# A change to a kernel

A Trainium2 kernel in raw Bass. Each change is traced through the code before it is run; then its result is given, and at the end why.

## The inputs

From the reference program:

~~~python
D_MODEL = 1024
BATCH = 1
SEQ = 512
DEPTH = 2
GRID_W = 64
CTX_LEN = 256
CHUNK = 128
A_GROUPS = 4
A_W = D_MODEL // 2
A_GROUP_DIM = A_W // A_GROUPS
B_HEAD_DIM = 64
B_W = D_MODEL // 2
B_HEADS = B_W // B_HEAD_DIM
WIN_H = 8
WIN_W = 16
MIX_IN = 2 * A_W + 3 * B_W
MIX_OUT = A_W + B_W
CONV_K = 31
CONV_W = D_MODEL
FFN = 4 * D_MODEL
N_EVEN = (DEPTH + 1) // 2
N_ODD = DEPTH // 2
EPS = 1e-6
NEG = -1e30
CHUNK_2 = 64
Q_BLOCK = 128
N_A_LAYERS = DEPTH // 2
N_B_LAYERS = DEPTH - N_A_LAYERS
HEAD_DIM = 64
FOX_HEADS = D_MODEL // HEAD_DIM
DIFF_HEADS = D_MODEL // (2 * HEAD_DIM)
DIFF_V_DIM = 2 * HEAD_DIM
D_FF = 2816
CONV_WIDTH = 3
ROPE_THETA = 10000.0
LN_EPS = 1e-5
RMS_EPS = 1e-5
DN_ALPHA = (2 * DEPTH) ** 0.25
DN_BETA = (8 * DEPTH) ** -0.25
_drawn_inputs = setup_inputs
def setup_inputs(seed=0):
    out = dict(first_inputs(seed))
    for name, value in second_inputs(seed + 1).items():
        if name != "x":
            out[name + "_2"] = value
    return out
def setup_inputs(seed=0):
    import zlib
    import numpy as np
    out = dict(_drawn_inputs(seed))
    spreads = {}
    factors = {'ctx': 83.264,
     'ln_v_g': 23.121,
     'b_sp': 10.768,
     'rpb': 64.0,
     'b_pw1': 8.0,
     'b_dw': 7.974,
     'ln_c_g': 5.343,
     'ln_c_b': 8.0,
     'b_pw2': 8.0,
     'b_lambda_2': 3.184,
     'b_subln_g_2': 83.556,
     'ffn_conv_b_2': 6.414,
     'c_ctx': 8.0}
    for name, (base, spread) in spreads.items():
        noise = np.random.default_rng([zlib.crc32(name.encode()), seed]).standard_normal(out[name].shape)
        drawn = base * np.exp(spread * noise) if base else spread * noise
        out[name] = __import__('jax').numpy.asarray(drawn.astype(out[name].dtype))
    for name, factor in factors.items():
        out[name] = (out[name] * factor).astype(out[name].dtype)
    return out
~~~

## The kernel

This version passes the check below. Parts that the changes do not touch are left out, as marked.

~~~python
import concourse.bass as bass
from concourse import mybir
from contextlib import ExitStack
F32 = mybir.dt.float32
F32R = mybir.dt.float32r
ALU = mybir.AluOpType
ACT = mybir.ActivationFunctionType
AX = mybir.AxisListType
ALPHA = (2 * 2) ** 0.25
NRAW = 4
NHL = 2
# ... lines 12 to 18 stand in the diff
]
VC = {}
_at = 0
for _n, _w in VEC_LAYOUT:
    VC[_n] = _at
# ... lines 24 to 26 left out
class Signal:
    sure = False
    def __init__(self, handle):
        self.h, self.n, self.at = handle, 0, {}
    def inc(self, *key, by=1):
        self.n += by
        self.at[key] = self.n
        return self.h, by
    def also(self, *key):
        self.at[key] = self.n
    def of(self, *key):
        return self.h, self.at[key] if Signal.sure else self.at.get(key, 0)
    def past(self, *key):
        return self.h, self.at.get(key, 0)
    def now(self):
        return self.h, self.n
# ... lines 43 to 45 left out
    def wait_ge(self, h, v):
        if self.had.get(id(h), 0) < v:
            self.e.wait_ge(h, v)
            self.had[id(h)] = v
class Counting:
    def then_inc(self, h, by):
        return self
    def wait_ge(self, h, v):
        return self
    def matmul(self, *a, **k):
        return self
# ... lines 57 to 59 left out
def program(nc, I, out):
    ctx = ExitStack()
    with ctx:
        base = [(nc.sbuf_base + 31) // 32 * 32]
        GATES = nc.dram_tensor("gates", (16, 512), F32, kind="Internal").ap()
        def at(name, shape, dt, off):
            return nc.alloc_sbuf_tensor_at(name, shape, dt, offset=off)
# ... lines 67 to 70 left out
        def sb(name, shape, dt=F32):
            n = 4
            for s in shape[1:]:
                n *= s
            return at(name, shape, dt, grab(n))
# ... lines 76 to 79 left out
        HHI = sb("HHI", [128, 8, 512], F32R)
        HLO = sb("HLO", [128, 8, 512], F32R)
        gofs = grab(32768)
        qofs = grab(16384)
        GHI = at("GHI", [128, 8, 512], F32R, gofs)
        GLO = at("GLO", [128, 8, 512], F32R, gofs + 16384)
        G1 = at("G1", [128, 8, 512], F32, gofs)
        G2 = at("G2", [128, 8, 512], F32, gofs + 16384)
        Q1 = at("Q1", [128, 8, 512], F32, qofs)
        CX = at("CX", [128, 8, 256], F32, gofs)
        HCHI = at("HCHI", [128, 8, 256], F32R, gofs + 8192)
# ... lines 91 to 97 stand in the diff
        IDT = sb("IDT", [128, 128])
        ONE = sb("ONE", [128, 128])
        SC = sb("SC", [128, 16])
        MOD = sb("MOD", [128, 96])
        MODC = sb("MODC", [128, 16])
        AB = sb("AB", [128, 64])
# ... lines 104 to 109 stand in the diff
        T = [at(f"T{i}", [128, 512], F32, sofs + 2048 * i)[:, :] for i in range(14)]
        S1, S2 = [at(f"S{i + 1}", [128, 512], F32, sofs + 2048 * (14 + i)) for i in range(2)]
        PS = [ctx.enter_context(nc.psum_tensor(f"PS{i}", [128, 512], F32)) for i in range(8)]
        def V(name, i=0, p=128):
            return VEC[0:p, VC[name] + i:VC[name] + i + 1]
        chunks, weights = [], []
        mods_behind = {}
        stage = {}
# ... lines 118 to 181 left out
        def signal(name):
            sigs[name] = Signal(ctx.enter_context(nc.semaphore(name)))
            return sigs[name]
        raw = [signal(f"raw{s}") for s in range(NRAW)]
        (l_vec, l_idt, l_x, l_mk, l_cx, l_lng, l_wsp, l_bsp, l_cm, l_rc, l_rs) = [
# ... lines 187 to 192 stand in the diff
            signal("p_" + n) for n in ("gemm", "stat", "spread", "mvec", "msum", "score", "trans", "pv", "conv", "row")]
        whi, aev, square, affine, ex, put, half_a, small_a, diag = [
            signal("a_" + n) for n in ("whi", "ev", "square", "affine", "exp", "put", "hi", "small", "diag")]
# ... lines 196 to 202 stand in the diff
        at_t = lambda name, shape, off: at(name, shape, F32, sofs + off)
        MK, KT, VT, UT, GT, QT = CM, Q1[:, 0:4, :], Q1[:, 4:8, :], G1[:, 0:4, :], G1[:, 4:8, :], G2[:, 0:4, :]
        AOH, AOL = [at(n, [128, 4, 512], F32R, o) for n, o in (("AOH", gofs + 16384), ("AOL", qofs))]
        LNG, WSP, BSP = T[10], T[11], T[12]
        ST6 = at_t("ST6", [128, 256], 19456)
        LA = [[T[0], T[1]], [T[2], T[3]]]
# ... lines 209 to 228 left out
            MIX_DONE[_b].append((_c, _key))
        BIAS = [(p, v, o) for p in range(4) for v in range(3) for o in range(2)]
        BIAS_AT = [[] for _ in range(17)]
# ... lines 232 to 243 stand in the diff
        SB = SM[:, 24:56]
        FOX_UNITS = []
# ... lines 246 to 282 left out
        for _n, (_i, _, _) in enumerate(weights):
# ... lines 284 to 286 left out
        def ready_all(sig, *key):
            return lambda k, half: [(sig, key + (k,))]
# ... lines 289 to 292 left out
        def src_of(hi, lo, ready, order=range(8)):
            return (lambda k: (hi[:, order[k], :], lo[:, order[k], :])), ready
# ... lines 295 to 297 left out
        def spec(mean, ecol, A, B, halves=True, keep=True, mods=None):
# ... lines 299 to 303 left out
        TR = {
# ... lines 305 to 310 left out
        SQ = [T[6], T[7], T[8], T[9]]
# ... lines 312 to 318 left out
        def tensor(pe):
            free = {b: [] for b in range(8)}
            rot, ring = [0], [GB]
            def next_bank():
                rot[0] += 1
                return ring[0][rot[0] % len(ring[0])]
            def opened(b):
                for s, key in free[b]:
                    pe.wait_ge(*s.of(*key))
# ... lines 328 to 338 left out
            def feat(*a, mid=None, at_k=None, **kw):
                for k in feat_steps(*a, **kw):
                    if k == at_k:
                        mid()
# ... lines 343 to 355 left out
            def lead(us, src, by, half=None, bs=None, mids=None):
                bs = bs or [next_bank() for _ in us]
                s0 = HALF[half].start if half is not None else 0
                w = 256 if half is not None else 512
                for k in range(8):
                    for b, (n, c0, M, key) in zip(bs, us):
                        if k == 0:
                            pe.wait_ge(*wlo.of(n))
                            if half != 1:
                                opened(b)
                        ins = three(PS[b][0:M, s0:s0 + w], n, c0, M, k, src, half, k == 7)
                    if mids and k in mids:
                        mids[k]()
                ins.then_inc(*gemm.inc("lead", us[0][3], half))
                for b, (n, c0, M, key) in zip(bs, us):
                    where[key] = b
                    gemm.also(*key)
                    gemm.also("w", n)
                    free[b] = [(by, key)]
                return bs
# ... lines 376 to 398 left out
            def ones_sum(o, x, start):
                return pe.e.matmul(o, x, ONE[:, 0:1], start=start, stop=True, skip_group_check=True)
# ... lines 401 to 405 left out
            def stats(tr, half):
# ... lines 407 to 418 left out
                sq = sq_tile(7, half)
# ... lines 420 to 455 left out
            def tail(tr, name, n0, src, pair, end=False, begun=False):
                if not begun:
                    if pair:
                        lead([(n0, 0, 128, (name, 0, None)), (n0, 128, 128, (name, 1, None))], src, dev)
                    else:
                        feat(n0, 0, src, (name, 0, None), dev)
                        feat(n0, 128, src, (name, 1, None), dev)
                    feat(n0 + 1, 0, src, (name, 2, None), dev)
                    feat(n0 + 1, 128, src, (name, 3, None), dev)
                for half in (0, 1):
                    for m in range(4, 8):
                        mid, at_k = None, None
                        if half and m == 4:
                            mid, at_k = lambda: stats(tr, 0), 3
                        if half and m == 6:
                            mid, at_k = lambda: spreads(tr, 0), 2
                        feat(n0 + m // 2, m % 2 * 128, src, (name, m, half), dev, half=half, mid=mid, at_k=at_k)
                    gemm.also("free", tr, half)
                if end:
                    stats(tr, 1)
# ... lines 476 to 662 left out
            def ffn(l, tr, after):
                n = stage["ffn%d" % l]
                h = src_of(HHI, HLO, ready_half(tr))
                for qd in range(4):
# ... lines 667 to 679 left out
                    if qd == 3:
                        tail(after, ("o", l), n, g, False)
# ... lines 682 to 684 left out
                gemm.also("gdone", l)
            ffn(0, "t0", "t1")
            n = stage["pw1"]
# ... lines 688 to 722 stand in the diff
            spread_out(7, 0, 12, 4).then_inc(*spread.inc("cv", "mean"))
            free[7] = [(centred, ("cv", 7, 0))]
            pe.wait_ge(*norm.of("cv", "y"))
# ... lines 726 to 732 stand in the diff
            head("t3", [(n, 0, 16, ("gate",))], [(n + 1, 128 * u, 128, ("fq", u)) for u in range(2)], h, dev, n + 2)
            for u in range(2):
                free[where["fq", u]] = [(aev if u else dev, ("fq", u))]
            for u in range(2):
                feat(n + 2, 128 * u, h, ("fk", u), aev if u else dev)
            ring[0] = (3, 4, 7)
            na = stage["aout"]
# ... lines 740 to 974 left out
        def scalar(act):
# ... lines 976 to 980 left out
            def ahead(n):
                if n + 1 < len(weights):
                    split(n + 1)
# ... lines 984 to 1000 left out
            def apply(tr, half, k):
                sp, sl = TR[tr], HALF[half]
# ... lines 1003 to 1023 left out
            def tail(tr, name, n, evac=None, begun=False):
                for m in range(4):
                    if m % 2 == 0 and not (begun and m == 0):
                        ahead(n + m // 2)
                    if evac:
                        evac(m, None)
                    feed(tr, m, None)
                ahead(n + 2)
                for m in range(4, 8):
                    if evac:
                        evac(m, 0)
                    feed(tr, m, 0)
                for m in range(4, 8):
                    if m == 6:
                        ahead(n + 3)
                    if m >= 6:
                        apply(tr, 0, 2 * m - 12)
                        apply(tr, 0, 2 * m - 11)
                    if evac:
                        evac(m, 1)
                    feed(tr, m, 1)
                for k in range(4, 8):
                    apply(tr, 0, k)
# ... lines 1047 to 1060 left out
            def full_apply(name, hi, A, B, N, func2=None, w=()):
                for k in range(8):
# ... lines 1063 to 1072 left out
                    act.e.activation(hi[:, k, :], T[k % 3][:, 0:N], ACT.Identity, scale=A(k), bias=B(k)).then_inc(
# ... lines 1074 to 1077 left out
            act.e.activation(S1[:, 0:256], CX[:, 0, :], ACT.Square).then_inc(*square.inc("cx", 0))
            for k in range(1, 8):
                act.wait_ge(*total.of(*(("cx", k - 4) if k > 4 else ("x0", k + 3))))
                act.e.activation(SQ[k % 4][:, 0:256], CX[:, k, :], ACT.Square).then_inc(*square.inc("cx", k))
# ... lines 1082 to 1095 left out
            def bias_of(n):
                p, v, o = BIAS[n]
                act.e.dma_start(BH[:, n % 8, :], I["rpb"][2 * p + o, v, :, :]).then_inc(*l_bh[n % 8].inc(n, by=16))
            act.wait_ge(*hlo.of("cx", 7))
            act.wait_ge(*total.of("cx", 7))
# ... lines 1101 to 1112 left out
            def a_put(i, o):
# ... lines 1114 to 1116 left out
                act.e.activation(PTA[i % 2][o], PS[(2, 3)[o]][:, :], ACT.Copy).then_inc(*put.inc("a", i, o))
            def a_high(p):
                act.wait_ge(*pv.of("a", 4 * p + 3))
                act.e.activation(by_columns(AOH[:, p, :], 16, True), by_columns(PS[6][:, :], 16), ACT.Copy).then_inc(*half_a.inc("ao", p))
# ... lines 1121 to 1133 left out
            for i in range(19):
# ... lines 1135 to 1156 left out
                if i >= 15:
# ... lines 1158 to 1160 left out
                    act.e.activation(HHI[:, g, :], UT[:, g, :], ACT.Copy).then_inc(*half_a.inc("a", g))
            tail("t0", "wout", stage["wout"], begun=True)
            def ffn(l, tr, after):
                n = stage["ffn%d" % l]
                for qd in range(4):
# ... lines 1166 to 1168 left out
                    for m in range(8):
# ... lines 1170 to 1172 left out
                        if q >= 3:
                            act.wait_ge(*ff.of("sq", l, q - 3))
                        copy((name, m), T[q % 3], name=("z", l, q))
                        aev.also(name, m)
                        act.wait_ge(*ff.of("sq", l, q))
                        if m == 0:
                            act.wait_ge(*gemm.past("gfree", l, qd))
                        act.e.activation(GHI[:, m, :], T[3 + q % 3], ACT.Copy).then_inc(*half_a.inc("g", l, q))
                    n += 4
                    if qd == 3:
                        tail(after, ("o", l), n)
                    else:
                        for c in range(4):
                            ahead(n + c)
# ... lines 1187 to 1235 stand in the diff
                    act.wait_ge(*hlo.of("cv", k - 3))
                act.e.activation(T[k % 3], T[3 + k % 3], ACT.Silu, scale=V("ln_c_g", k), bias=V("ln_c_b", k)).then_inc(
                    *affine.inc("cv", k, "x"))
                act.wait_ge(*affine.now())
                act.wait_ge(*gemm.of("glu", 7, 1))
                act.e.activation(HHI[:, k, :], T[k % 3], ACT.Copy).then_inc(*affine.inc("cv", k, "h"))
            def pw2_out(m, half):
                w, s = (512, 0) if half is None else (256, 0)
                q = m if half in (None, 0) else m + 4
                if q < 3:
                    act.wait_ge(*hlo.of("cv", 7))
                if q >= 3:
                    p = q - 3
                    act.wait_ge(*dev.of("x", "t2", *((p, None) if p < 4 else (p, 0) if p < 8 else (p - 4, 1))))
                if q == 0:
# ... lines 1251 to 1257 stand in the diff
            head("t3", n)
            act.wait_ge(*small_d.of("fmin"))
            act.e.activation(CTS[0:16, :], CTS[0:16, :], ACT.Exp).then_inc(*small_a.inc("fexp"))
            act.wait_ge(*small_a.now())
            act.e.activation(CTS[0:16, :], CTS[0:16, :], ACT.Ln, bias=1.0).then_inc(*small_a.inc("fln"))
            act.wait_ge(*gemm.of("gdone", 1))
            copy(("fq", 1), G1[:, 1, :], scale=-0.125)
# ... lines 1265 to 1267 left out
            def gates(p):
                for hh in (2 * p, 2 * p + 1):
                    if p >= 3:
                        act.wait_ge(*soft.of("b", 4 * p - 9, hh % 2, "add"))
                    act.e.dma_start(CKB[hh % 6], GATES[hh, :].partition_broadcast(128)).then_inc(*l_ck[hh % 6].inc(hh, by=16))
            act.wait_ge(*small_d.of("scan"))
            act.e.dma_start(GATES[:, :], CTS[0:16, :]).then_inc(*l_ck[6].inc(0, by=16))
            act.wait_ge(*l_ck[6].of(0))
            act.wait_ge(*hlo.of("t3", 7, 1))
# ... lines 1277 to 1283 left out
            def b_put(i, o):
# ... lines 1285 to 1289 left out
                act.e.activation(PTBS[o][:, 0:t + 1, t * 128:(t + 1) * 128], s, ACT.Copy).then_inc(*put.inc("b", i, o))
            for i in range(34):
# ... lines 1292 to 1299 left out
                if i % 4 == 1 and i >= 5:
                    p = i // 4 - 1
                    act.wait_ge(*pv.of("b", p))
                    act.e.activation(GHI[:, p, :], PS[6][:, :], ACT.Copy).then_inc(*half_a.inc("bo", p))
# ... lines 1304 to 1313 left out
            def cffn(l, tr, after):
                n = stage["cffn%d" % l]
                for gi, (g0, cnt) in enumerate(GRP):
                    for mm in range(cnt):
# ... lines 1318 to 1322 left out
                        for u in range(2):
                            q = 2 * m + u
                            if q >= 3:
                                act.wait_ge(*ff.of("c3", l, q - 3))
                            copy(("c", l, m, u), T[q % 3])
                        za = ZC[2 * m % 5]
                        act.wait_ge(*ff.of("c3", l, 2 * m))
                        act.e.activation(za, za, ACT.Silu).then_inc(*small_a.inc("silu", l, m))
                        act.wait_ge(*ff.of("prod", l, m))
                        if mm == 0:
                            act.wait_ge(*gemm.past("cfree", l, gi))
                        act.e.activation(GHI[:, mm, :], za, ACT.Copy).then_inc(*half_a.inc("c", l, m))
# ... lines 1335 to 1419 left out
        def vector(dve):
# ... lines 1421 to 1449 left out
            def ahead(n):
                modulate(n)
                if n + 1 < len(weights):
                    split(n + 1)
# ... lines 1454 to 1488 left out
                    dve.e.tensor_scalar(mu, PS[3][:, 4 + q0:6 + q0], 1.0 / 1024, None, ALU.mult).then_inc(*norm.inc(tr, half, "mean"))
                    dve.wait_ge(*norm.now())
                    dve.e.tensor_tensor(a2, mu, mu, ALU.mult).then_inc(*norm.inc(tr, half, "square"))
# ... lines 1492 to 1509 left out
                        dve.e.tensor_tensor(S1[:, :], X[:, 0, :], X[:, 1, :], ALU.add).then_inc(*total.inc(tr, "mean", 1))
# ... lines 1511 to 1513 left out
                        dve.e.tensor_tensor(S1[:, sl], S1[:, sl], X[:, m, sl], ALU.add).then_inc(*total.inc(tr, "mean", m, half))
# ... lines 1515 to 1525 left out
            def apply(tr, half, k):
                sp, b, sl = TR[tr], (4, 7)[half], HALF[half]
# ... lines 1528 to 1566 left out
            def tail(tr, name, n, upd, end=False, begun=False):
                def piece(m, half):
                    upd(m, half)
                    feed(tr, m, half)
                for m in range(4):
                    if m % 2 == 0 and not (begun and m == 0):
                        ahead(n + m // 2)
                    piece(m, None)
                ahead(n + 2)
                for m in range(4, 8):
                    piece(m, 0)
                stats(tr, 0)
                piece(4, 1)
                piece(5, 1)
                ahead(n + 3)
                for m in (6, 7):
                    apply(tr, 0, 2 * m - 12)
                    apply(tr, 0, 2 * m - 11)
                    piece(m, 1)
                if end:
                    stats(tr, 1)
                for k in range(4, 8):
                    apply(tr, 0, k)
# ... lines 1590 to 1675 left out
            def a_min(i, o):
# ... lines 1677 to 1680 left out
                dve.wait_ge(*bias.of(n_))
# ... lines 1682 to 1724 left out
            def g_low(g):
                dve.wait_ge(*half_a.of("a", g))
                dve.wait_ge(*gemm.of("win"))
                dve.e.tensor_tensor(HLO[:, g, :], UT[:, g, :], HHI[:, g, :], ALU.subtract).then_inc(*soft.inc("au", g))
# ... lines 1729 to 1757 left out
            def ffn(l, tr, after):
                n = stage["ffn%d" % l]
                for qd in range(4):
# ... lines 1761 to 1763 left out
                    for m in range(8):
# ... lines 1765 to 1770 left out
                        if q >= 3:
                            dve.wait_ge(*ff.of("g", l, (q - 3) // 8, (q - 3) % 8))
# ... lines 1773 to 1777 left out
                        dve.e.tensor_tensor(GLO[:, m, :], y, GHI[:, m, :], ALU.subtract).then_inc(*ff.inc("g", l, qd, m))
# ... lines 1779 to 1788 left out
                            dve.e.scalar_tensor_tensor(out=X[:, m, :], in0=PS[where[("o", l, qd), m]][:, :], scalar=mcol_of(l, 5)(m),
                                                       in1=X[:, m, :], op0=ALU.mult, op1=ALU.add).then_inc(*dev.inc(("o", l, qd), m))
# ... lines 1791 to 1837 stand in the diff
            dve.e.tensor_tensor(a2, mu, mu, ALU.mult).then_inc(*norm.inc("cv", "square"))
            dve.wait_ge(*norm.now())
            dve.e.scalar_tensor_tensor(out=v, in0=PS[3][:, 0:4], scalar=1.0 / 1024, in1=a2, op0=ALU.mult,
                                       op1=ALU.subtract).then_inc(*norm.inc("cv", "read"))
            dve.wait_ge(*norm.now())
            dve.e.tensor_scalar(v, v, EPS[0], None, ALU.add).then_inc(*norm.inc("cv", "eps"))
            newton(v, y, a2, ("cv",))
            def cv_low(k):
                dve.wait_ge(*affine.of("cv", k, "h"))
                dve.e.tensor_tensor(HLO[:, k, :], T[k % 3], HHI[:, k, :], ALU.subtract).then_inc(*hlo.inc("cv", k))
            for k in range(8):
                t = T[3 + k % 3]
                dve.wait_ge(*spread.of("cv", "mean"))
                if k >= 3:
                    dve.wait_ge(*affine.of("cv", k - 3, "x"))
                dve.e.tensor_tensor(t, CO[:, k, :], PS[7][:, :], ALU.subtract).then_inc(*centred.inc("cv", k, 0))
                dve.wait_ge(*centred.now())
                dve.wait_ge(*spread.of("cv"))
                dve.e.tensor_tensor(t, t, PS[4][:, :], ALU.mult).then_inc(*centred.inc("cv", k, 1))
# ... lines 1857 to 1860 left out
            dve.e.tensor_tensor(AB[:, 24:32], VEC[:, VC["b_pw2"]:VC["b_pw2"] + 8], MOD[:, 64:72], ALU.mult).then_inc(*ab.inc("gb"))
            def pw2_add(m, half):
                w = 512 if half is None else 256
                sl = slice(0, 512) if half is None else HALF[half]
                q = m if half in (None, 0) else m + 4
                dve.wait_ge(*aev.of("pw2z", m, half))
# ... lines 1867 to 1873 stand in the diff
            dve.wait_ge(*gemm.of("gate"))
            dve.wait_ge(*ff.of("g", 1, 3, 7))
            dve.e.tensor_scalar(LF[0:16, :], PS[where["gate",]][0:16, :], V("b_f", 0, 16), None, ALU.add).then_inc(*dev.inc("gate"))
# ... lines 1877 to 1890 left out
            def b_min(i, o):
                q, nk, hh = 2 * (i % 2) + o, (4 - i % 4) * 128, i // 4 * 2 + o
                dve.wait_ge(*score.of("b", i, o))
                dve.wait_ge(*masked.of(i, o))
# ... lines 1895 to 1927 left out
            def cffn(l, tr, after):
                n = stage["cffn%d" % l]
                for gi, (g0, cnt) in enumerate(GRP):
                    for mm in range(cnt):
# ... lines 1932 to 1937 left out
                        for u in range(2):
# ... lines 1939 to 1944 left out
                            if q >= 5:
                                dve.wait_ge(*ff.of("c", l, *GI[(q - 5) // 2]))
                            elif l == 0 and u == 0:
                                dve.wait_ge(*pv.of("b", 7))
                            dve.e.tensor_scalar(z, y, VEC[:, wc + 2:wc + 3], VEC[:, bc:bc + 1], ALU.mult, ALU.add).then_inc(
                                *ff.inc("c1", l, q))
                            dve.wait_ge(*ff.now())
                            dve.e.scalar_tensor_tensor(out=z[:, 1:512], in0=y[:, 0:511], scalar=VEC[:, wc + 1:wc + 2], in1=z[:, 1:512],
                                                       op0=ALU.mult, op1=ALU.add).then_inc(*ff.inc("c2", l, q))
                            dve.wait_ge(*ff.now())
                            dve.e.scalar_tensor_tensor(out=z[:, 2:512], in0=y[:, 0:510], scalar=VEC[:, wc:wc + 1], in1=z[:, 2:512],
                                                       op0=ALU.mult, op1=ALU.add).then_inc(*ff.inc("c3", l, q))
                        dve.wait_ge(*small_a.of("silu", l, m))
                        dve.wait_ge(*ff.now())
                        dve.e.tensor_tensor(zs[0], zs[0], zs[1], ALU.mult).then_inc(*ff.inc("prod", l, m))
# ... lines 1960 to 1962 left out
                        dve.e.tensor_tensor(GLO[:, mm, :], zs[0], GHI[:, mm, :], ALU.subtract).then_inc(*ff.inc("c", l, gi, mm))
# ... lines 1964 to 1966 left out
                    else:
                        for m in range(8):
# ... lines 1969 to 1972 left out
                            dve.wait_ge(*hlo.of(tr, 7, 1))
# ... lines 1974 to 1981 left out
            dve.e.tensor_tensor(SM[0:64, 16:17], V("lam", 0, 64), V("lam", 1, 64), ALU.mult).then_inc(*small_d.inc("lam", 0))
            dve.e.tensor_tensor(SM[0:64, 17:18], V("lam", 2, 64), V("lam", 3, 64), ALU.mult).then_inc(*small_d.inc("lam", 1))
            def rope(key):
# ... lines 1985 to 1994 left out
                dve.e.tensor_tensor(halves[1], SWS[q % 2], halves[1], ALU.add).then_inc(*ff.inc("rope", q))
# ... lines 1996 to 2001 left out
            dve.e.tensor_scalar(SM[:, 22:23], V("subln_g"), 1.0 - LAM_INIT, None, ALU.mult).then_inc(*small_d.inc("lam", 4))
# ... lines 2003 to 2033 left out
            def c_rms(p):
                s1 = SD[:, 8 * (p % 2):8 * (p % 2) + 8]
                v = NRM[:, 0:8]
                dve.wait_ge(*stat.of("c", p))
# ... lines 2038 to 2094 left out
        def gpsimd(pool):
            pool.e.memset(ONE[:, :], 1.0).then_inc(*one.inc(0))
            pool.wait_ge(*hlo.of("cx", 7))
            pool.wait_ge(*total.of("cx", 7))
            pool.e.memset(BH[:, 8, :], 0.0).then_inc(*bias.inc("zero"))
            for n in range(24):
# ... lines 2101 to 2103 left out
                for x, j in enumerate(TILES[(0, 1, 3)[v]]):
                    B = BH[:, n % 8, 128 * x:128 * x + 128]
                    M = MK[:, 32 * v + 16 * x:32 * v + 16 * x + 16]
                    B = B.rearrange("p (e r c) -> p e r c", e=2, c=8)
                    M = M.rearrange("p (e c) -> p e c", e=2).unsqueeze(2).to_broadcast([128, 2, 8, 8])
# ... lines 2109 to 2115 stand in the diff
                    hh, t = i // 4 * 2 + o, 3 - i % 4
                    pool.wait_ge(*l_ck[hh % 6].of(hh))
                    if t < 3:
                        pool.wait_ge(*soft.of("b", i - 1, o, "add"))
                    c = CKB[hh % 6][:, t * 128:(t + 1) * 128]
                    pool.e.tensor_tensor(c, c, CM[:, :], ALU.add).then_inc(*masked.inc(i, o))
        def sync(sp):
            def fetch(i):
# ... lines 2124 to 2128 left out
                if 0 <= j < 8:
                    sp.wait_ge(*mvec.of(j))
                elif j in USE:
                    sig, key = USE[j]
                    sp.wait_ge(*sig.of(*key))
                for a, m, src in pieces:
                    dst = RAW[s][:, :] if nk == 0 else RAW[s][:, 0:nk * n].rearrange("p (k c) -> p k c", c=n)[:, :, a:a + m]
                    sp.e.dma_start(dst, src).then_inc(*raw[s].inc(i, by=16))
            def load(sig, dst, src, *key):
                sp.e.dma_start(dst, src).then_inc(*sig.inc(*(key or (0,)), by=16))
# ... lines 2139 to 2150 left out
            def swap(key):
                q, src = ROPES.index(key), (G1 if key[0] == "dq" else G2)[:, key[1], :]
                sp.wait_ge(*aev.of(*key))
                if q >= 2:
                    sp.wait_ge(*ff.of("rope", q - 2))
                for qd in range(4):
                    b = qd ^ 1
                    load(l_sw[q % 2], SWS[q % 2][32 * qd:32 * qd + 32, :, :],
                         src[32 * b:32 * b + 32, :].rearrange("p (a c) -> p a c", a=2), key)
            swaps = {}
# ... lines 2161 to 2166 stand in the diff
                if i == cut["bh"]:
                    sp.wait_ge(*bias.of(23))
                    load(l_cm, CM[:, :], I["cmask"])
                if i == weights[stage["diff"] + 1][0] + NRAW:
                    sp.wait_ge(*small_a.of("silu", 0, 21))
# ... lines 2172 to 2177 stand in the diff
                i += 1
            outs = out.rearrange("(k p) t -> p k t", p=128)
            sp.wait_ge(*affine.of("t7", 0, 7, "x"))
            load(l_out[0], outs[:, :, HALF[0]], X[:, :, HALF[0]])
            for c in range(2):
                sp.wait_ge(*affine.of("t7", 1, 4 * c + 3, "x"))
                load(l_out[1 + c], outs[:, 4 * c:4 * c + 4, HALF[1]], X[:, 4 * c:4 * c + 4, HALF[1]])
            for s in l_out:
                sp.wait_ge(*s.of(0))
# ... lines 2187 to 2193 left out
        def _(e):
            sync(Lane(e))
        @block.scalar
        def _(e):
            scalar(Lane(e))
        @block.vector
        def _(e):
            vector(Lane(e))
        @block.gpsimd
        def _(e):
            gpsimd(Lane(e))
        @block.tensor
        def _(e):
            tensor(Lane(e))
def kernel(**inputs):
# ... lines 2209 to 2211 left out
    A = {k: np.asarray(v) for k, v in inputs.items()}
    def col(v):
        return v.reshape(-1, 128).T
    def narrow(v):
        r = np.zeros((128, v.shape[1]), v.dtype)
        r[:v.shape[0]] = v
        return r
    f32 = np.float32
    parts = {
        "c": np.concatenate([col(A["c"][0]), col(A["c_ctx"])], 1),
# ... lines 2222 to 2228 stand in the diff
        "fcb": np.concatenate([col(A["ffn_conv_b_2"][l]) for l in range(2)], 1),
        "lag": np.concatenate([col(A["ln_attn_g_2"][l]) for l in range(2)], 1),
        "lab": np.concatenate([col(A["ln_attn_b_2"][l]) for l in range(2)], 1),
        "lfg": np.concatenate([col(A["ln_ffn_g_2"][l]) for l in range(2)], 1),
        "lfb": np.concatenate([col(A["ln_ffn_b_2"][l]) for l in range(2)], 1),
        "b_f": narrow(A["a_b_f_2"][0].reshape(16, 1)), "lam": narrow(A["b_lambda_2"][0].T),
        "eps": np.tile(np.array([[1e-6, 1e-5]], f32), (128, 1)),
# ... lines 2236 to 2272 left out
    I = {k[3:]: nc.dram_tensor(k, v.shape, mybir.dt.from_np(v.dtype), kind="ExternalInput").ap() for k, v in arrays.items()}
# ... lines 2274 to 2277 left out
~~~

## The check

Each version is built for the chip and then run in the instruction-level simulator with its race detector on. The run must end, and the outputs must be finite and agree with the reference within bounds. A version can fail by a data race, a semaphore race, a deadlock, NaN or inf, wrong values, a read of memory that it has not written, or a refusal by the build. The simulator fills memory that was never written with NaN and refuses most reads of bytes that still belong to an earlier tile.

## Change 1, to the kernel above

~~~diff
--- before.py
+++ after.py
@@ -12,7 +12,7 @@
 NEGV = -1e30
 EPS = (1e-6, 1e-5)
 VEC_LAYOUT = [
-    ("c", 16), ("b_mod", 96), ("norm_g", 32), ("b_pw1", 16), ("w_dw", 248), ("b_dw", 8),
+    ("c", 16), ("b_mod", 96), ("norm_g", 32), ("b_pw1", 16), ("w_dw", 256), ("b_dw", 8),
     ("ln_c_g", 8), ("ln_c_b", 8), ("b_pw2", 8), ("final_g", 8), ("subln_g", 1),
     ("fcw", 264), ("fcb", 88), ("lag", 16), ("lab", 16), ("lfg", 16), ("lfb", 16),
     ("b_f", 1), ("lam", 4), ("eps", 2),
@@ -91,7 +91,8 @@
         HCLO = at("HCLO", [128, 8, 256], F32R, gofs + 16384)
         KC = at("KC", [128, 4, 256], F32, gofs + 24576)
         VCX = at("VCX", [128, 2, 512], F32, gofs + 28672)
-        YP = at("YP", [128, 8, 542], F32, gofs)
+        YP = at("YP", [128, 2, 544], F32, gofs)
+        ST = at("ST", [128, 3, 4, 540], F32, gofs + 4352)
         QV = at("QV", [128, 4, 1024], F32, qofs)
         ACC = sb("ACC", [128, 2048])
         VEC = sb("VEC", [128, NVEC])
@@ -104,6 +105,7 @@
         SM = sb("SM", [128, 64])
         CM = sb("CM", [128, 128])
         NRM = sb("NRM", [128, 48])
+        DG = sb("DG", [128, 32])
         sofs = base[0]
         room = nc.sbuf_usable_end - sofs
         assert room >= 16 * 2048, room
@@ -187,6 +189,7 @@
             signal("l_" + n) for n in ("vec", "idt", "x", "mk", "cx", "lng", "wsp", "bsp", "cm", "rc", "rs")]
         l_bh = [signal(f"l_bh{s}") for s in range(8)]
         l_ck = [signal(f"l_ck{s}") for s in range(7)]
+        l_st = [signal(f"l_st{s}") for s in range(3)]
         l_sw = [signal(f"l_sw{s}") for s in range(2)]
         l_out = [signal(f"l_out{s}") for s in range(3)]
         gemm, stat, spread, mvec, msum, score, trans, pv, conv, row = [
@@ -196,7 +199,7 @@
         wlo, dev, total, norm, centred, hlo, ff, mod, mcol, ab, soft, tap, small_d = [
             signal("d_" + n) for n in ("wlo", "ev", "total", "norm", "centred", "hlo", "ff", "mod", "mcol", "ab", "soft",
                                        "tap", "small")]
-        one, bias, pad, masked = [signal("g_" + n) for n in ("one", "bias", "pad", "masked")]
+        one, bias, pad, masked, taps = [signal("g_" + n) for n in ("one", "bias", "pad", "masked", "taps")]
         HALF = (slice(0, 256), slice(256, 512))
         GB = (0, 1, 2, 5, 6)
         where = {}
@@ -232,12 +235,8 @@
         for _n in range(8, 24):
             _p, _v, _o = BIAS[_n - 8]
             BIAS_AT[4 * _p + (0, 2, 3)[_v]].append(_n)
-        CO, WD, NV, T7 = Q1, VC["w_dw"], 5, 24
-        DGA = ACC[:, :].rearrange("p (j c) -> p j c", c=128)
-        DGB = at("DGB", [128, 15, 128], F32, gofs + 17344)
-        DGC = at("DGC", [128, 15, 128], F32, gofs + 25024)
-        CONVS = [(5, 0, 16, DGA), (5, 16, 31, DGB), (6, 16, 31, DGC), (6, 0, 16, DGA), (7, T7, 31, DGB)]
-        CV_ORDER = (0, 1, 2, 3, 5, 4, 6, 7)
+        CO, WD = Q1, VC["w_dw"]
+        WB = [ACC[:, 1024 * i:1024 * i + 1024].rearrange("p (g b c) -> p g b c", g=4, b=8) for i in range(2)]
         LF, CTS, CKB, LB = T[0], T[1], [T[2], T[11], T[12], T[13], S1[:, :], S2[:, :]], T[3:7]
         PTB = at_t("PTB", [128, 4, 512], 7 * 2048)
         PTBS = [PTB, ACC[:, :].rearrange("p (j q) -> p j q", j=4)]
@@ -688,35 +687,39 @@
             h = src_of(HHI, HLO, ready_half("t1"))
             head("t1", [(n, 128 * u, 128, ("glu", 0, u)) for u in range(2)], [(n + 1, 128 * u, 128, ("glu", 1, u)) for u in range(2)],
                  h, ff, n + 2)
-            for m in range(8):
-                if m >= 2:
-                    feat(n + m, 0, h, ("glu", m, 0), ff)
-                    feat(n + m, 128, h, ("glu", m, 1), aev)
-                else:
-                    free[where["glu", m, 1]] = [(aev, ("glu", m, 1))]
-            b = None
-            for i, (m, j0, j1, D) in enumerate(CONVS):
-                if i % 2 == 0:
-                    b = where["cv", m] = next_bank()
-                    opened(b)
-                pe.wait_ge(*diag.of(i))
-                pe.wait_ge(*ff.of("glu", m, 0))
-                for j in range(j0, j1):
-                    ins = pe.e.matmul(PS[b][:, :], D[:, j - j0, :], YP[:, m, j:j + 512], start=j == j0 and i in (0, 2, 4),
-                                      stop=j == j1 - 1 and i in (1, 3, 4))
-                ins.then_inc(*conv.inc(i))
-                free[b] = [(tap, ("add",))] if i == 4 else [(aev, ("cv", m))]
-            for q, m in enumerate(CV_ORDER):
+            def taps_of(m):
+                b = where["cv", m] = next_bank()
+                opened(b)
+                pe.wait_ge(*taps.of(m))
+                pe.wait_ge(*l_st[m % 3].of(m))
+                for q in range(8):
+                    for g in range(4):
+                        ins = pe.e.matmul(PS[b][32 * g:32 * g + 32, :], WB[m % 2][:, g, q, :], ST[:, m % 3, g, 4 * q:4 * q + 512],
+                                          start=q == 0, stop=q == 7, skip_group_check=True)
+                ins.then_inc(*conv.inc(m))
+                free[b] = [(dev, ("cv", m)), (square, ("cv", m))]
+            for u in range(2):
+                free[where["glu", u, 1]] = [(aev, ("glu", u, 1))]
+            for m in range(2, 8):
+                feat(n + m, 0, h, ("glu", m, 0), ff)
+                feat(n + m, 128, h, ("glu", m, 1), aev)
+                taps_of(m - 2)
+            taps_of(6)
+            pe.wait_ge(*total.of("cv", 5))
+            opened(3)
+            for t in range(4):
+                ones_sum(PS[3][:, t:t + 1], S2[:, t * 128:(t + 1) * 128], t == 0)
+            for t in range(4):
+                ones_sum(PS[3][:, 4 + t:5 + t], S1[:, t * 128:(t + 1) * 128], False)
+            taps_of(7)
+            for m in (6, 7):
+                pe.wait_ge(*dev.of("cv", m))
+                for t in range(4):
+                    ones_sum(PS[3][:, 4 + t:5 + t], CO[:, m, t * 128:(t + 1) * 128], False)
                 pe.wait_ge(*square.of("cv", m))
-                pe.wait_ge(*(aev.of("cv", m) if m in (5, 6) else tap.of("add") if m == 7 else tap.of(m, 30)))
-                if q == 0:
-                    opened(3)
-                sq = SQ[q % 4]
                 for t in range(4):
-                    ones_sum(PS[3][:, t:t + 1], sq[:, t * 128:(t + 1) * 128], q == 0 and t == 0)
-                for t in range(4):
-                    ins = ones_sum(PS[3][:, 4 + t:5 + t], CO[:, m, t * 128:(t + 1) * 128], False)
-                ins.then_inc(*stat.inc("cv", m))
+                    ins = ones_sum(PS[3][:, t:t + 1], SQ[m % 4][:, t * 128:(t + 1) * 128], False)
+            ins.then_inc(*stat.inc("cv"))
             free[3] = [(norm, ("cv", "read"))]
             pe.wait_ge(*norm.of("cv", "mean"))
             opened(7)
@@ -726,7 +729,9 @@
             opened(4)
             spread_out(4, 0, 4, 4).then_inc(*spread.inc("cv"))
             free[4] = [(centred, ("cv", 7, 1))]
-            tail("t2", "pw2", stage["pw2"], src_of(HHI, HLO, ready_all(hlo, "cv")), True)
+            n, h = stage["pw2"], src_of(HHI, HLO, ready_all(hlo, "cv"))
+            lead([(n + m // 2, m % 2 * 128, 128, ("pw2", m, None)) for m in range(4)], h, dev)
+            tail("t2", "pw2", n, h, True, begun=True)
             ffn(1, "t2", "t3")
             n = stage["fox"]
             h = src_of(HHI, HLO, ready_half("t3"))
@@ -1187,49 +1192,26 @@
                     n += 4
             ffn(0, "t0", "t1")
             n = stage["pw1"]
-            dq = [(i, j) for i in range(3) for j in range(CONVS[i][1], CONVS[i][2])]
-            def diags(count):
-                for _ in range(min(count, len(dq))):
-                    i, j = dq.pop(0)
-                    one_diag(i, j)
-            def one_diag(i, j):
-                m, j0, j1, D = CONVS[i]
-                ins = act.e.activation(D[:, j - j0, :], IDT[:, :], ACT.Copy, scale=VEC[:, WD + m * 31 + j:WD + m * 31 + j + 1])
-                if j == j1 - 1:
-                    ins.then_inc(*diag.inc(i))
             def glu(m):
                 if m >= 3:
                     act.wait_ge(*ff.of("glu", m - 3, 0))
                 copy(("glu", m, 1), T[m % 3], func=ACT.Sigmoid, bias=V("b_pw1", 8 + m))
             head("t1", n)
             act.wait_ge(*ff.of("sq", 0, 31))
+            def squares(m):
+                act.wait_ge(*conv.of(m))
+                if m >= 4:
+                    act.wait_ge(*total.of("cv", m - 4))
+                act.e.activation(SQ[m % 4], PS[where["cv", m]][:, :], ACT.Square, bias=V("b_dw", m)).then_inc(*square.inc("cv", m))
             glu(0)
-            act.wait_ge(*msum.of(1, 2))
-            act.wait_ge(*gemm.of("gdone", 0))
-            diags(6)
             glu(1)
             for m in range(2, 8):
                 ahead(n + m)
                 glu(m)
-                diags(7)
-            diags(99)
-            def cv_out(i):
-                m = CONVS[i][0]
-                act.wait_ge(*conv.of(i))
-                act.e.activation(CO[:, m, :], PS[where["cv", m]][:, :], ACT.Identity, bias=V("b_dw", m)).then_inc(*aev.inc("cv", m))
-            act.wait_ge(*conv.of(0))
-            for j in range(CONVS[3][1], CONVS[3][2]):
-                one_diag(3, j)
-            act.wait_ge(*conv.of(1))
-            for j in range(CONVS[4][1], CONVS[4][2]):
-                one_diag(4, j)
-            cv_out(1)
-            cv_out(3)
-            for q, m in enumerate(CV_ORDER):
-                act.wait_ge(*(aev.of("cv", m) if m in (5, 6) else tap.of("add") if m == 7 else tap.of(m, 30)))
-                if q >= 4:
-                    act.wait_ge(*stat.of("cv", CV_ORDER[q - 4]))
-                act.e.activation(SQ[q % 4], CO[:, m, :], ACT.Square).then_inc(*square.inc("cv", m))
+                squares(m - 2)
+            ahead(n + 8)
+            squares(6)
+            squares(7)
             for k in range(8):
                 act.wait_ge(*centred.of("cv", k, 1))
                 if k >= 3:
@@ -1251,7 +1233,7 @@
                     act.wait_ge(*ab.of("gb"))
                 copy(("pw2", m, half), T[q % 3][:, 0:w], N=w, func=ACT.Identity, scale=mcol_of(1, 2)(m), bias=AB[:, 24 + m:25 + m],
                      name=("pw2z", m, half))
-            tail("t2", "pw2", stage["pw2"], pw2_out)
+            tail("t2", "pw2", stage["pw2"], pw2_out, begun=True)
             act.wait_ge(*dev.of("x", "t2", 7, 1))
             ffn(1, "t2", "t3")
             n = stage["fox"]
@@ -1791,47 +1773,41 @@
                     n += 4
             ffn(0, "t0", "t1")
             n = stage["pw1"]
-            todo, order = [], [None]
-            def one_tap(m, j):
-                c = VEC[:, WD + m * 31 + j:WD + m * 31 + j + 1]
-                if j == 0:
-                    dve.wait_ge(*ff.of("glu", m, 0))
-                    dve.e.tensor_scalar(CO[:, m, :], YP[:, m, 0:512], c, V("b_dw", m), ALU.mult, ALU.add).then_inc(*tap.inc(m, j))
-                else:
-                    dve.wait_ge(*tap.of(m, j - 1))
-                    dve.e.scalar_tensor_tensor(out=CO[:, m, :], in0=YP[:, m, j:j + 512], scalar=c, in1=CO[:, m, :], op0=ALU.mult,
-                                               op1=ALU.add).then_inc(*tap.inc(m, j))
-            def some(count):
-                for _ in range(count):
-                    if todo:
-                        x = ([x for x in todo if x[0] != order[0]] or todo)[0]
-                        todo.remove(x)
-                        order[0] = x[0]
-                        one_tap(*x)
             def glu(m):
                 dve.wait_ge(*aev.of("glu", m, 1))
                 dve.wait_ge(*gemm.of("glu", m, 0))
                 dve.wait_ge(*pad.of(1))
-                dve.e.scalar_tensor_tensor(out=YP[:, m, 15:527], in0=PS[where["glu", m, 0]][:, :], scalar=V("b_pw1", m), in1=T[m % 3],
+                if m >= 2:
+                    dve.wait_ge(*l_st[(m - 2) % 3].of(m - 2))
+                dve.e.scalar_tensor_tensor(out=YP[:, m % 2, 15:527], in0=PS[where["glu", m, 0]][:, :], scalar=V("b_pw1", m), in1=T[m % 3],
                                            op0=ALU.add, op1=ALU.mult).then_inc(*ff.inc("glu", m, 0))
-                if m < NV or m == 7:
-                    todo.extend((m, j) for j in range(31 if m < NV else T7))
+            def out_of(m):
+                dve.wait_ge(*conv.of(m))
+                dve.e.tensor_scalar(CO[:, m, :], PS[where["cv", m]][:, :], V("b_dw", m), None, ALU.add).then_inc(*dev.inc("cv", m))
+            def totals(m):
+                if m == 0:
+                    total.also("cv", 0)
+                    return
+                dve.wait_ge(*dev.of("cv", m))
+                dve.wait_ge(*total.now())
+                a, b = (CO[:, 0, :], SQ[0]) if m == 1 else (S1[:, :], S2[:, :])
+                dve.e.tensor_tensor(S1[:, :], a, CO[:, m, :], ALU.add).then_inc(*total.inc("cv", m, "mean"))
+                dve.wait_ge(*square.of("cv", m))
+                dve.e.tensor_tensor(S2[:, :], b, SQ[m % 4], ALU.add).then_inc(*total.inc("cv", m))
             head("t1", n)
             dve.wait_ge(*gemm.of("gdone", 0))
             glu(0)
             glu(1)
-            some(14)
             for m in range(2, 8):
                 ahead(n + m)
-                some(5)
                 glu(m)
-                some(6)
-            some(len(todo))
-            dve.wait_ge(*conv.of(4))
-            dve.wait_ge(*tap.now())
-            dve.e.tensor_tensor(CO[:, 7, :], CO[:, 7, :], PS[where["cv", 7]][:, :], ALU.add).then_inc(*tap.inc("add"))
+                out_of(m - 2)
+                totals(m - 2)
+            ahead(n + 8)
+            out_of(6)
+            out_of(7)
             v, y, a2, mu = (NRM[:, 4 * j:4 * j + 4] for j in range(4))
-            dve.wait_ge(*stat.of("cv", 7))
+            dve.wait_ge(*stat.of("cv"))
             dve.wait_ge(*spread.of("t1", 1))
             dve.e.tensor_scalar(mu, PS[3][:, 4:8], 1.0 / 1024, None, ALU.mult).then_inc(*norm.inc("cv", "mean"))
             dve.wait_ge(*norm.now())
@@ -1867,7 +1843,7 @@
                 dve.wait_ge(*dev.now())
                 dve.e.tensor_tensor(X[:, m, sl], X[:, m, sl], T[q % 3][:, 0:w], ALU.add).then_inc(*dev.inc("pw2", m, half))
                 dev.also("x", "t2", m, half)
-            tail("t2", "pw2", stage["pw2"], pw2_add)
+            tail("t2", "pw2", stage["pw2"], pw2_add, begun=True)
             ffn(1, "t2", "t3")
             n = stage["fox"]
             head("t3", n)
@@ -2109,7 +2085,22 @@
                     pool.e.tensor_tensor(B, M, B, ALU.subtract).then_inc(*bias.inc(n))
             pool.wait_ge(*gemm.of("gdone", 0))
             pool.e.memset(YP[:, :, 0:15], 0.0).then_inc(*pad.inc(0))
-            pool.e.memset(YP[:, :, 527:542], 0.0).then_inc(*pad.inc(1))
+            pool.e.memset(YP[:, :, 527:544], 0.0).then_inc(*pad.inc(1))
+            for a in range(4):
+                d = IDT[:, 32 * a:32 * a + 32]
+                if a == 0:
+                    pool.e.tensor_copy(DG[:, :], d).then_inc(*taps.inc("diag", a))
+                else:
+                    pool.wait_ge(*taps.now())
+                    pool.e.tensor_tensor(DG[:, :], DG[:, :], d, ALU.add).then_inc(*taps.inc("diag", a))
+            pool.wait_ge(*taps.now())
+            pool.wait_ge(*msum.of(1, 2))
+            for m in range(8):
+                if m >= 2:
+                    pool.wait_ge(*conv.of(m - 2))
+                w = VEC[:, WD + 32 * m:WD + 32 * m + 32].unsqueeze(2).to_broadcast([128, 32, 32])
+                pool.e.tensor_tensor(WB[m % 2].rearrange("p g b c -> p (g b) c"), DG[:, :].unsqueeze(1).to_broadcast([128, 32, 32]), w,
+                                     ALU.mult).then_inc(*taps.inc(m))
             pool.wait_ge(*l_cm.of(0))
             for i in range(32):
                 for o in (0, 1):
@@ -2161,6 +2152,15 @@
             for c, key in [(0, ("dk", 0)), (0, ("dk", 4)), (1, ("dq", 0)), (1, ("dq", 4))] + [u[:2] for u in DIFF_UNITS]:
                 if key[0] != "dv":
                     swaps.setdefault(weights[stage["diff"] + c + 2][0] + NRAW, []).append(key)
+            stacks = {weights[stage["pw1"] + m + 2][0] + NRAW: m for m in range(8)}
+            def stack(m):
+                sp.wait_ge(*ff.of("glu", m, 0))
+                if m >= 3:
+                    sp.wait_ge(*conv.of(m - 3))
+                for g in range(4):
+                    for a in range(4):
+                        sp.e.dma_start(ST[32 * a:32 * a + 32, m % 3, g, :], YP[32 * g:32 * g + 32, m % 2, a:a + 540]).then_inc(
+                            *l_st[m % 3].inc(m, by=16))
             i = 12
             cut = {"bh": weights[stage["wout"]][0] + NRAW + 1, "cm": weights[stage["wout"] + 1][0] + NRAW + 1}
             while i < len(chunks):
@@ -2172,6 +2172,8 @@
                     sp.wait_ge(*ff.of("c", 0, 2, 5))
                     load(l_rc, RC[:, :], I["ropec"])
                     load(l_rs, RS[:, :], I["ropes"])
+                if i in stacks:
+                    stack(stacks[i])
                 for key in swaps.get(i, ()):
                     swap(key)
                 fetch(i)
@@ -2222,7 +2224,7 @@
         "b_mod": np.concatenate([col(A["b_mod"][0]), col(A["b_mod"][1])], 1),
         "norm_g": np.concatenate([col(A["norm_g"][l, j]) for l in range(2) for j in range(2)], 1),
         "b_pw1": col(A["b_pw1"][0]),
-        "w_dw": A["w_dw"][0].reshape(31, 8, 128).transpose(2, 1, 0).reshape(128, 248),
+        "w_dw": np.pad(A["w_dw"][0], ((0, 1), (0, 0))).reshape(8, 4, 8, 4, 32).transpose(1, 4, 2, 3, 0).reshape(128, 256),
         "b_dw": col(A["b_dw"][0]), "ln_c_g": col(A["ln_c_g"][0]), "ln_c_b": col(A["ln_c_b"][0]),
         "b_pw2": col(A["b_pw2"][0]), "final_g": col(A["final_g"]), "subln_g": col(A["b_subln_g_2"][0]),
         "fcw": A["ffn_conv_w_2"].reshape(2, 3, 44, 128).transpose(3, 0, 2, 1).reshape(128, 264),
~~~

### Trace

1. Hunks in order.
   - `w_dw` grows from 248 to 256 columns.
   - `YP` becomes [128,2,544] at gofs, and `ST` [128,3,4,540] sits at gofs+4352. `DG` [128,32] is new.
   - Semaphores `l_st` (3) and `taps` are new.
   - The diagonal buffers go; `WB` takes two halves of `ACC`.
   - PE gets `taps_of`, new statistics into PS[3], and a four-unit `lead` for pw2.
   - ACT gets `squares`. DVE gets `out_of` and `totals`.
   - Pool builds `DG` and `WB`. The sync queue gets `stack`.
   - The host packs `w_dw` anew.

2. Space. YP is 2·544·4 = 4352 bytes, so ST begins exactly where it ends. ST is 3·4·540·4 = 25920, ending at 30272 of 32768. VEC and DG add 32 + 128 bytes to a total that cannot be formed; the growth is small.

3. Arithmetic of the taps.
   - The host reshape is (q, a, m, g, c), transposed to (a, c, m, g, q). So partition 32a+c, column 32m+8g+q holds tap 4q+a of channel 128m+32g+c.
   - DG sums the four 32-column blocks of IDT, giving 1 where p mod 32 equals the column.
   - WB[p,g,q,c] is therefore diagonal in each block.
   - ST[32a+c, slot, g, x] = YP[32g+c, m%2, x+a]. The matmul reads ST from 4q, so output c sums w[4q+a]·YP[4q+a+t], the former convolution.
   - The last read ends at 28+512 = 540, and the copy ends at 3+540 = 543 of 544. Tap 31 is zero, and pads 527:544 are set. Values agree.

4. PSUM flags. Each `g` writes 32 partitions at 32g with `start=q == 0`. The Trainium skill's PSUM page makes a clear cover the bank times the written quadrants, so the four groups do not disturb each other. Different column tiles may share a bank on disjoint partitions. K=128, M=32, N=512 fits one bank.

5. Ring of ST and YP. Could `stack(3)` overwrite slot 0 early? It waits `conv.of(0)`. For YP, `glu(2)` waits `l_st[0].of(0)`, which is 16 DMAs of 16 = 256, the full count. Increments for m=3 follow `ff.of("glu", 3, 0)` (after DVE's wait) and conv(0) (after PE's wait). Last slots: m=6 reaches 768 on `l_st[0]`, m=7 reaches 512 on `l_st[1]`. No wait can be met by another generation.

6. Sync queue order. `stack(m)` sits before chunk first(n+m+2)+4 and waits glu(m). For m from 2, glu(m) follows `ahead(n+m)`, which splits n+m+1, whose chunks all lie earlier. For m=0 the head is left out, but `swaps` uses the same offsets for the first weights of its stage. conv(m-3) needs only weight n+m-1. No cycle appears in the printed lines.

7. Pool. Each add into DG waits `taps.now()`, and the first WB write waits `msum.of(1, 2)`, the wait ACT formerly made before writing DGA in ACC. Slot reuse waits `conv.of(m - 2)`. IDT and VEC have no wait here; `gemm.of("gdone", 0)` comes long after their use in the pipeline, though the loading waits are not printed. Broadcast shapes are all [128,32,32] and the operands are in SBUF, legal for Pool.

8. SQ ring. `total.also("cv", 0)` records the count before totals(1), yet totals(1) reads SQ[0]. May squares(4) overwrite SQ[0] first? squares(4) waits conv(4), which follows feat of glu 6 on PE and so `wlo.of(n+6)`. DVE makes that split in its m=5 trip, after totals(2) in trip 4 waited `total.now()`, which covers totals(1). That chain orders it. squares(5), (6) and (7) wait totals 1, 2 and 3 directly.

9. Statistics. PE reads S1 and S2 after `total.of("cv", 5)`, then adds CO and SQ for 6 and 7 after `dev` and `square`. The only start is at t=0, so the other columns overwrite once and then add. The result has eight terms in each column. Later writers of S1 follow DVE's `stat.of("cv")`.

10. pw2. `lead` names keys ("pw2", 0..3, None), and `begun=True` skips the four units in PE and the first `ahead` in ACT and DVE. `ahead(n + 8)` supplies weight n+9 before it is needed. Whether `modulate(n + 8)`, now ahead of conv 6 and 7, writes ACC is in left-out lines, so that stays undecided.

11. The bank of taps m, `PS[where["cv", m]]`, has two readers. ACT: `act.wait_ge(*conv.of(m))`, then a Square activation from `PS[where["cv", m]][:, :]`. DVE: `dve.wait_ge(*conv.of(m))`, then `tensor_scalar(CO[:, m, :], PS[where["cv", m]][:, :], ...)`. Does any line order the two?
    - For m=0, ACT's extra wait is skipped (m<4). DVE waits nothing of `square` before `out_of(0)`; `totals` waits `square` only afterwards.
    - For m=4, ACT waits only an early total. For m=6, DVE has no wait but conv(6), and ACT only conv(6) and total 2, long past.
    - `free[b]` protects the bank from PE, not the readers from each other.
    - So both engines start on the same increment and read all four quadrants of one bank.

12. The Trainium skill's PSUM page counts ScalarE-read against VectorE-read on one bank and quadrant as a PSUM collision, reads against reads included, with wrong data for colliding readers. The former code gave the two glu halves separate banks and evacuated each conv bank with one engine.

13. Weighing. Arithmetic, rings, statistics and queue order close. The unordered pair of reads in step 11 is met first, at m=0, and recurs for every m. The doubt is whether the detector counts two reads of one bank as a conflict; if it does not, the version should pass apart from the unseen ACC point. The forecast is a PSUM bank conflict.

Verdict before the run: it fails with a data race (chance of passing: 45 in 100).

### Result

The version failed with a data race.

~~~text
PsumBankConflict: PSUM bank conflict (core 0): Activation READ(PS5) and the earlier DVE READ(PS5) both use PSUM bank 5, partitions 0-31, and nothing orders them: the earlier instruction is DVE instruction #629 and engine Activation is only synchronized with DVE instructions through #625.
Prior Instruction I-5047 : DVE TensorScalarPtr wait:S[p_conv]>=1 out=[dt.float32@Q1_64_set:[[4096, 128], [1, 512]]] in=[dt.float32@PS5_set:[[512, 128], [1, 512]], dt.float32@VEC_74_set+416:[[880, 128], [1, 1]]] op0=AluOpType.add reverse0=False op1=AluOpType.bypass reverse1=False apply_transpose=False is_tensor_scalar_addr=False is_scalar_tensor_tensor=False is_tensor_tensor_scan=False negate_second_output=False  update:S[d_ev]++1
Current Instruction I-1697 : ACT Activation wait:S[p_conv]>=1 out=[dt.float32@T6_91_set:[[512, 128], [1, 512]]] in=[dt.float32@PS5_set:[[512, 128], [1, 512]], dt.float32@VEC_74_set+416:[[880, 128], [1, 1]], 1, 0] func=ActivationFunctionType.Square  update:S[a_square]++1
~~~

## Trying a fix

Step 11 found this fault. The message's DVE #629 is `out_of` and its Activation is `squares`; both wait only `p_conv`>=1, the m=0 pair on PS5. A repair must order the two reads. In `out_of` it covers every m, beside the `square` wait of `totals`.

~~~diff
--- before.py
+++ after.py
@@ -1784,4 +1784,5 @@
             def out_of(m):
                 dve.wait_ge(*conv.of(m))
+                dve.wait_ge(*square.of("cv", m))
                 dve.e.tensor_scalar(CO[:, m, :], PS[where["cv", m]][:, :], V("b_dw", m), None, ALU.add).then_inc(*dev.inc("cv", m))
             def totals(m):
~~~

Each DVE read of a conv bank now follows the completed Square from that bank. `squares(m)` needs only conv m and, from m=4, total m-4, which DVE has issued before `out_of(m)`, so no cycle appears in the printed lines. Space and counts are unchanged. The remaining risk is a second fault hidden behind this one: left-out lines of `split` and `modulate`, Pool's use of IDT and VEC, or the reuse of ACC. Chance of passing: 77 in 100.

The patched version passed the check.

The run passed, though not on a chip: the added wait puts each Square before DVE's read of that bank. It cures the fault and gives up their overlap. "A repair must order the two reads" is too strong: leaving the bank one reader also serves. "`squares(m)` needs only conv m" is false too: in ACT's program order every `squares` also sits behind `ahead` and `glu`. The lines of `split` are left out, so that no deadlock arises rests on the run. The waits of `totals` on `square` are now redundant.

## Why change 1 failed

The rule comes from the message and agrees with the Trainium skill's PSUM page: two engines on one bank and quadrant conflict, reads included, unless something orders them. Before the change ACT alone read the convolution banks of m = 5 and 6, and DVE alone that of m = 7. On a chip overlapping reads risk status 1004 and wrong data; this kernel was not run on one.

The trace in hindsight. The forecast was right; steps 11 and 12 decided it, down to m = 0. Step 5 is false in "m=7 reaches 512 on `l_st[1]`": slot 1 serves m = 1, 4 and 7, three rounds of 256, so it reaches 768; slot 2, with m = 2 and 5, ends at 512. Its conclusion stands.

The result settles step 13's doubt: the checker does count two reads of one bank. Step 10's doubt over `modulate(n + 8)` and ACC rested on left-out lines; the patched version keeps those lines and passed, which settles it for the simulator alone. Steps 6 and 7 also leaned on left-out lines (the body of `head`, the loading waits). The failing run stopped at the pair of m = 0, so the recurrence for later m was not shown by a run.

To carry over. When a change gives one quadrant of a PSUM bank a second reader on another engine, check that a wait, or a chain of waits, orders the two reads: a shared wait on the producer and a free list that PE alone consults do not. A wait of one reader on the other's completion does.
